# A change to a kernel

A Trainium2 kernel in Tile for eight cores. Each change is traced through the code before it is run; then its result is given, and at the end why.

## The inputs

From the reference program:

~~~python
D_MODEL = 2048
BATCH = 1
SEQ = 256
DEPTH = 1
CHUNK = 64
HEAD_DIM = 64
SWA_HEADS = (D_MODEL // 2) // HEAD_DIM
SWA_KV_HEADS = 2
SWA_GROUP = SWA_HEADS // SWA_KV_HEADS
WINDOW = 128
WINDOW_CHUNKS = WINDOW // CHUNK
BAND = WINDOW_CHUNKS * CHUNK
SB_HEADS = (D_MODEL // 2) // HEAD_DIM
SB_BLOCK = 128
NUM_BUCKETS = 32
MAX_DISTANCE = 128
W_QA = SWA_HEADS * HEAD_DIM
W_KVA = SWA_KV_HEADS * HEAD_DIM
W_SB = SB_HEADS * HEAD_DIM
MIX_WIDTH = W_QA + W_SB
IN_WIDTH = W_QA + 2 * W_KVA + 3 * W_SB
SPLITS = (W_QA, W_QA + W_KVA, W_QA + 2 * W_KVA, W_QA + 2 * W_KVA + W_SB, W_QA + 2 * W_KVA + 2 * W_SB)
D_FF = -(-8 * D_MODEL // (3 * 256)) * 256
N_MOD = 6
EPS = 1e-6
kernel_name = "hybrid_swa_sink_stickbreak_adaln_block"
_drawn_inputs = setup_float32
def setup_float32(seed: int = 0) -> dict:
    key = jax.random.key(0)
    ks = jax.random.split(key, 20)
    f32 = jnp.float32
    nrm = lambda k, shape, s: jax.random.normal(k, shape, f32) * s
    return {
        "x": nrm(ks[0], (BATCH, SEQ, D_MODEL), 1.0),
        "c": nrm(ks[1], (BATCH, D_MODEL), 1.0),
        "w_ada": nrm(ks[2], (DEPTH, D_MODEL, N_MOD * D_MODEL), 0.5 * D_MODEL ** -0.5),
        "b_ada": nrm(ks[3], (DEPTH, N_MOD * D_MODEL), 0.01),
        "g_mix": 1.0 + nrm(ks[4], (DEPTH, D_MODEL), 0.02),
        "w_in": nrm(ks[5], (DEPTH, D_MODEL, IN_WIDTH), D_MODEL ** -0.5),
        "b_in": nrm(ks[6], (DEPTH, IN_WIDTH), 0.02),
        "rel_bias": nrm(ks[7], (NUM_BUCKETS, SWA_HEADS), 0.5),
        "sinks": nrm(ks[8], (DEPTH, SWA_HEADS), 1.0),
        "g_out_a": 1.0 + nrm(ks[9], (DEPTH, W_QA), 0.02),
        "g_out_b": 1.0 + nrm(ks[10], (DEPTH, W_SB), 0.02),
        "w_o": nrm(ks[11], (DEPTH, MIX_WIDTH, D_MODEL), MIX_WIDTH ** -0.5),
        "b_o": nrm(ks[12], (DEPTH, D_MODEL), 0.02),
        "g_ffn": 1.0 + nrm(ks[13], (DEPTH, D_MODEL), 0.02),
        "w_gate": nrm(ks[14], (DEPTH, D_MODEL, D_FF), D_MODEL ** -0.5),
        "w_up": nrm(ks[15], (DEPTH, D_MODEL, D_FF), D_MODEL ** -0.5),
        "w_down": nrm(ks[16], (DEPTH, D_FF, D_MODEL), D_FF ** -0.5),
        "g_final": 1.0 + nrm(ks[17], (D_MODEL,), 0.02),
    }
def setup_float32(seed=0):
    import zlib
    import numpy as np
    out = dict(_drawn_inputs(seed))
    spreads = {}
    factors = {'b_ada': 3.798,
     'g_mix': 8.0,
     'b_in': 3.714,
     'sinks': 8.0,
     'g_out_a': 8.0,
     'g_out_b': 8.0,
     'b_o': 8.0,
     'g_ffn': 8.0,
     'g_final': 2.838}
    for name, (base, spread) in spreads.items():
        noise = np.random.default_rng([zlib.crc32(name.encode()), seed]).standard_normal(out[name].shape)
        drawn = base * np.exp(spread * noise) if base else spread * noise
        out[name] = __import__('jax').numpy.asarray(drawn.astype(out[name].dtype))
    for name, factor in factors.items():
        out[name] = (out[name] * factor).astype(out[name].dtype)
    return out
def setup_inputs():
    return {k: jnp.asarray(v).astype(jnp.bfloat16) for k, v in setup_float32(0).items()}
~~~

## The kernel

This version passes the check below.

~~~python
import math
import numpy as np
import ml_dtypes
import concourse.bass as bass
from concourse import mybir
BF = mybir.dt.bfloat16
F32 = mybir.dt.float32
F16 = mybir.dt.float16
AF = mybir.ActivationFunctionType
OP = mybir.AluOpType
AX = mybir.AxisListType
ALL = ("core_a", "core_b", "hbm")
EPS = 1e-6
def input_shard_spec():
    return {
        "x": (None, None, ALL),
        "g_mix": (None, ALL),
        "w_in": (None, ALL, None),
        "rel_bias": (None, ALL),
        "sinks": (None, ALL),
        "g_out_a": (None, ALL),
        "g_out_b": (None, ALL),
        "w_o": (None, None, ALL),
        "b_o": (None, ALL),
        "g_ffn": (None, ALL),
        "w_gate": (None, None, ALL),
        "w_up": (None, None, ALL),
        "w_down": (None, ALL, None),
        "g_final": (ALL,),
    }
def t5_bucket(rel):
    n = np.abs(rel)
    nf = np.maximum(n, 1).astype(np.float32)
    scale = np.float32(math.log(128 / 8))
    large = 8 + (np.log(nf / np.float32(8)) / scale * np.float32(8)).astype(np.int32)
    large = np.minimum(large, 15)
    return (rel > 0).astype(np.int32) * 16 + np.where(n < 8, n, large)
def build_consts():
    p = np.arange(128)
    c = {}
    c["ident"] = np.eye(128)
    c["flip"] = np.eye(128)[::-1]
    c["negtri"] = -(p[:, None] > p[None, :]).astype(np.float32)
    z = np.zeros((128, 136))
    z[p, 7 + (p % 16) * 8] = 1
    c["zsel"] = z
    c["ma"] = (p[:, None] // 8 == p[None, :] // 8).astype(np.float32)
    rel = np.arange(320) - 191
    er = np.zeros((32, 320))
    bucket = t5_bucket(rel)
    ok = (rel >= -127) & (rel <= 127)
    er[bucket[ok], np.arange(320)[ok]] = 1
    off, cols = {}, 0
    for k, v in c.items():
        off[k] = (cols, v.shape[1])
        cols += v.shape[1]
    return np.concatenate([c[k] for k in c], axis=1).astype(ml_dtypes.bfloat16), off, er.astype(ml_dtypes.bfloat16)
def kernel(tc, ins, outs):
    nc = tc.nc
    G = [list(range(8))]
    cnp, coff, enp = build_consts()
    cdram = nc.inline_tensor(cnp, name="consts")
    edram = nc.inline_tensor(enp, name="buckets")
    ET = mybir.EngineType
    from contextlib import ExitStack
    with ExitStack() as es:
        es.enter_context(tc.manual_schedule())
        sb = es.enter_context(tc.sbuf_pool(name="sb", bufs=1))
        pp = es.enter_context(tc.psum_pool(name="pp", bufs=8))
        dr = es.enter_context(tc.tile_pool(name="dr", bufs=1, space=bass.MemoryType.DRAM))
        sb4 = es.enter_context(tc.sbuf_pool(name="sb4", bufs=5))
        sbs = es.enter_context(tc.sbuf_pool(name="sbs", bufs=3))
        def T(shape, dt, name):
            return sb.tile(shape, dt, name=name)
        def TB(shape, dt, name):
            return sb4.tile(shape, dt, name=name, tag="big")
        def TS(shape, dt, name, tag):
            return sbs.tile(shape, dt, name=name, tag=tag)
        def bank(dt=F32):
            n = 512 if dt == F32 else 1024
            return pp.tile([128, n], dt, name="ps", tag="ps")
        def mm(out, lhsT, rhs, start, stop):
            nc.tensor.matmul(out, lhsT, rhs, start=start, stop=stop, skip_group_check=True)
        cst = T([128, cnp.shape[1]], BF, "cst")
        def C(name, lo=0, hi=None):
            o, n = coff[name]
            return cst[:, o + lo:o + (n if hi is None else hi)]
        ident = C("ident")
        warm = T([128, 512], BF, "warm")
        onesb = warm[:, 0:128]
        er = T([32, 320], BF, "er")
        x_own = T([128, 2, 256], BF, "x_own")
        ccol = T([128, 16], BF, "ccol")
        ada1 = [TB([128, 4, 2, 256], BF, f"ada1{q}") for q in range(4)]
        sbw = es.enter_context(tc.sbuf_pool(name="sbw", bufs=1))
        w_in = sbw.tile([128, 2, 4352], BF, name="w_in", tag="wA")
        ada2 = sbw.tile([128, 16, 3, 256], BF, name="ada2", tag="wbig")
        adag = T([128, 16, 256], BF, "adag")
        w_o = T([128, 16, 256], BF, "w_o")
        rows1 = T([14, 128], BF, "rows1")
        rows2 = T([9, 128], BF, "rows2")
        vrow = T([1, 192], BF, "vrow")
        relb = T([32, 2], BF, "relb")
        sink = T([128, 2], BF, "sink")
        st1_r = T([128, 8, 2], F32, "st1_r")
        rkv = T([128, 8, 256], F16, "rkv")
        rqa = T([128, 8, 256], F16, "rqa")
        rqs = T([128, 8, 256], F16, "rqs")
        rks = T([128, 8, 256], F16, "rks")
        rvs = T([128, 8, 256], F16, "rvs")
        og = [T([128, 8, 260], BF, f"og{t}") for t in range(2)]
        yg = [T([128, 8, 260], BF, f"yg{t}") for t in range(2)]
        x1r = [T([128, 256], BF, f"x1r{t}") for t in range(2)]
        gr = T([128, 256], BF, "gr")
        gt2a = T([128, 8, 256], BF, "gt2a")
        rD = [r[:].bitcast(BF).rearrange("p r f -> p (r f)") for r in (rks, rvs)]
        fin = [rqa[:].bitcast(BF), rqs[:].bitcast(BF)]
        recvs = [r[:] for r in (st1_r, rkv, rqa, rqs, rks, rvs, *og, *yg, *x1r, gr, gt2a)]
        NR = len(recvs)
        cc = es.enter_context(tc.collective(replica_groups=G, shared_outs=recvs, sems=NR + 12))
        sem_iter = iter(cc.sems)
        def bcast(dst, src, **kw):
            sem = next(sem_iter)
            inc = cc.remote_dma_broadcast_einops(dst, src, remote_sem=sem, **kw)
            cc.wait_inc(sem, inc, acquire=[dst])
        def gather(dst, src):
            bcast(dst, src, repeat="R p f -> S p R f")
        def gather_bits(dst, src):
            sem = next(sem_iter)
            I32 = mybir.dt.int32
            inc = cc.remote_dma_broadcast_einops(dst.bitcast(I32), src.bitcast(I32), remote_sem=sem, repeat="R p f -> S p R f")
            cc.wait_inc(sem, inc, acquire=[dst])
        def a2a_tok(dst, src, pat):
            bcast(dst, src, rearrange=pat, sizes={"S": 8})
        winv = ins["w_in"][0].rearrange("(b p) c -> p b c", p=128)
        nc.sync.dma_start(out=w_in[:, 0, 1280:2304], in_=winv[:, 0, 1280:2304])
        spid = nc.sync.partition_id()
        gpid = nc.gpsimd.partition_id()
        nc.scalar.dma_start(out=x_own[:], in_=ins["x"][0].rearrange("(t p) d -> p t d", p=128))
        nc.scalar.dma_start(out=ccol[:], in_=ins["c"][0].rearrange("(p k) -> p k", p=128))
        nc.scalar.dma_start(out=relb[:], in_=ins["rel_bias"][:, :])
        nc.scalar.dma_start(out=er[:], in_=edram[:, :])
        nc.scalar.dma_start(out=cst[:], in_=cdram[:, :])
        nc.scalar.preload_act_table_set("natural_log_exp_and_others")
        nc.vector.memset(warm[:], 1.0)
        wps = bank()
        def warm_up(n):
            for i in range(n):
                mm(wps[:], warm[:, 0:128], warm[:], True, True)
        warm_up(8)
        qaZ = T([128, 2, 256], F16, "qaZ")
        qsZ = T([128, 2, 256], F16, "qsZ")
        nc.vector.memset(qaZ[:], 0.0)
        nc.vector.memset(qsZ[:], 0.0)
        pn = T([128, 2, 2, 256], F16, "pn")
        nc.vector.memset(pn[:, 1, :, 0:64], 0.0)
        onesf = T([128, 128], F32, "onesf")
        nc.vector.memset(onesf[:], 1.0)
        nhalf = T([128, 2], F32, "nhalf")
        nc.vector.memset(nhalf[:], -0.5)
        epsc = T([128, 1], F32, "epsc")
        nc.vector.memset(epsc[:], EPS)
        st1 = T([128, 2], F32, "st1")
        for t in range(2):
            junk = TS([128, 256], F32, f"junkx{t}", "junk")
            nc.vector.scalar_tensor_tensor(out=junk[:], in0=x_own[:, t, :], scalar=1.0, in1=x_own[:, t, :], op0=OP.mult, op1=OP.mult, accum_out=st1[:, t:t + 1])
        cact = T([128, 16], F16, "cact")
        ce = T([128, 16], F32, "ce")
        nc.scalar.activation(out=ce[:], in_=ccol[:], func=AF.Exp, scale=-1.0)
        nc.vector.tensor_scalar(ce[:], ce[:], 1.0, None, OP.add)
        nc.vector.reciprocal(out=ce[:], in_=ce[:])
        nc.vector.tensor_tensor(out=cact[:], in0=ce[:], in1=ccol[:], op=OP.mult)
        cactf = T([128, 16], F32, "cactf")
        nc.vector.tensor_tensor(out=cactf[:], in0=ce[:], in1=ccol[:], op=OP.mult)
        ones16 = T([128, 128], F16, "ones16")
        nc.vector.memset(ones16[:], 1.0)
        hist = []
        depth = [4]
        SYNC = mybir.DependencyInfo(mybir.DependencyClass.Sync, mybir.DependencyReason.DATA)
        def ld(out, in_):
            i = nc.sync.dma_start(out=out, in_=in_)
            if len(hist) >= depth[0]:
                tc.add_manual_dep(i.ins, hist[-depth[0]].ins.name, SYNC, reason="prefetch depth")
            hist.append(i)
        adav = ins["w_ada"][0].rearrange("(p k) (j c) -> p k j c", p=128, j=6)
        for q in range(4):
            for j in range(2):
                ld(ada1[q][:, :, j, :], adav[:, 4 * q:4 * q + 4, j, bass.ds(spid * 256, 256)])
        trow = T([1, 320, 2], BF, "trow")
        for h in range(2):
            ps = bank()
            mm(ps[0:1, 0:320], relb[:, h:h + 1], er[:], True, True)
            nc.vector.tensor_copy(out=trow[:, :, h], in_=ps[0:1, 0:320])
        warm_up(3)
        skew = dr.tile([640], BF, name="skew")
        nc.sync.dma_start(out=skew[:].rearrange("(p f) -> p f", p=1), in_=trow[:].rearrange("p u h -> p (u h)"))
        for lo, hi in ((1280, 2304), (2304, 3328), (1024, 1280), (0, 1024), (3328, 4352)):
            if hi - lo > 256:
                for b in range(2):
                    if lo != 1280 or b:
                        ld(w_in[:, b, lo:hi], winv[:, b, lo:hi])
            else:
                ld(w_in[:, :, lo:hi], winv[:, :, lo:hi])
                bsk = T([128, 192, 2], BF, "bsk")
                nc.sync.dma_start(out=bsk[:].rearrange("p k h -> p (k h)"), in_=bass.AP(skew[:].tensor, skew[:].offset, [[2, 128], [1, 384]]))
        def ld_ada2(j):
            for q in range(4):
                ld(ada2[:, 4 * q:4 * q + 4, j, :], adav[:, 4 * q:4 * q + 4, 2 + j, bass.ds(spid * 256, 256)])
        def r2(ap):
            return ap.rearrange("o (b p) -> (o b) p", p=128)
        gq = nc.gpsimd
        badv = ins["b_ada"][0].rearrange("(j c) -> j c", j=6)
        gq.dma_start(out=rows1[0:2, :], in_=r2(ins["g_mix"][:, :]))
        for b in range(2):
            gq.dma_start(out=rows1[2 + 6 * b:8 + 6 * b, :], in_=badv[:, bass.ds(gpid * 256 + 128 * b, 128)])
        gather(st1_r[:], st1[:])
        kv = gpid // 4
        bq = ins["b_in"][0]
        b3 = bq[1280:4352].rearrange("(j c) -> j c", j=3)
        gq.dma_start(out=rows2[0:3, :], in_=b3[:, bass.ds(gpid * 128, 128)])
        gq.dma_start(out=rows2[3:4, :], in_=ins["b_in"][:, bass.ds(gpid * 128, 128)])
        gq.dma_start(out=rows2[4:5, 0:64], in_=ins["b_in"][:, bass.ds(kv * 64 + 1024, 64)])
        gq.dma_start(out=rows2[4:5, 64:128], in_=ins["b_in"][:, bass.ds(kv * 64 + 1024, 64)])
        gq.dma_start(out=vrow[:, 0:64], in_=ins["b_in"][:, bass.ds(kv * 64 + 1152, 64)])
        gq.dma_start(out=vrow[:, 64:192], in_=ins["b_in"][:, bass.ds(gpid * 128 + 3328, 128)])
        gq.dma_start(out=rows2[5:6, :], in_=ins["g_out_a"][:, :])
        gq.dma_start(out=rows2[6:7, :], in_=ins["g_out_b"][:, :])
        gq.dma_start(out=rows2[7:9, :], in_=r2(ins["g_ffn"][:, :]))
        gq.dma_start(out=sink[:], in_=ins["sinks"][:, :].to_broadcast([128, 2]))
        bo_row = T([1, 256], BF, "bo_row")
        gq.dma_start(out=bo_row[:], in_=ins["b_o"][:, :])
        gsend = T([128, 256], BF, "gsend")
        gt2 = T([128, 256], BF, "gt2")
        grow = T([1, 256], BF, "grow")
        gq.dma_start(out=grow[:], in_=ins["b_ada"][:, bass.ds(gpid * 256 + 5 * 2048, 256)])
        def late_small():
            gq.dma_start(out=gsend[:], in_=ins["g_final"][:].unsqueeze(0).to_broadcast([128, 256]))
        def cast(src, dt, name):
            t = T([128, 128], dt, name)
            nc.vector.tensor_copy(out=t[:], in_=src)
            return t
        ident16 = cast(ident, F16, "ident16")
        negtri16 = cast(C("negtri"), F16, "negtri16")
        negones16 = T([128, 128], F16, "negones16")
        nc.vector.memset(negones16[:], -1.0)
        mneg = T([128, 128], BF, "mneg")
        nc.vector.tensor_tensor(out=mneg[:], in0=C("negtri"), in1=ident, op=OP.subtract)
        nc.vector.tensor_scalar(mneg[:], mneg[:], 30000.0, None, OP.mult)
        selk = T([128, 2, 64], F16, "selk")
        nc.vector.tensor_copy(out=selk[:], in_=C("ident", 0, 64).unsqueeze(1).to_broadcast([128, 2, 64]))
        identf = cast(ident, F32, "identf")
        maf = cast(C("ma"), F32, "maf")
        def rstd_of(ssq, n, name, w):
            ms = T([128, w], F32, name + "_ms")
            r = T([128, w], F32, name + "_r")
            nc.vector.tensor_scalar(ms[:], ssq, 1.0 / n, EPS, OP.mult, OP.add)
            nc.gpsimd.tensor_tensor(out=r[:], in0=ms[:], in1=nhalf[:, 0:w], op=OP.pow)
            return r
        def rstd_act(ssq, n, name, w):
            r = T([128, w], F32, name + "_r")
            nc.scalar.activation(out=r[:], in_=ssq, func=AF.Ln, scale=1.0 / n, bias=epsc[:, 0:1])
            nc.scalar.activation(out=r[:], in_=r[:], func=AF.Exp, scale=-0.5)
            return r
        def bcast_cols(r, name):
            d = TS([128, 2, 128], BF, name + "_d", "junk")
            nc.vector.tensor_scalar(d[:, 0, :], identf[:], r[:, 0:1], None, OP.mult)
            nc.vector.scalar_tensor_tensor(out=d[:, 1, :], in0=identf[:], scalar=r[:, 0:1], in1=d[:, 0, :], op0=OP.mult, op1=OP.subtract)
            ps = bank()
            for i in range(2):
                mm(ps[:, 0:128], onesb, d[:, i, :], i == 0, i == 1)
            o = T([128, 128], F32, name + "_b")
            nc.scalar.copy(out=o[:], in_=ps[:, 0:128])
            return o
        ssx = T([128, 2], F32, "ssx")
        nc.vector.tensor_reduce(out=ssx[:], in_=st1_r[:].rearrange("p r s -> p s r"), axis=AX.X, op=OP.add)
        rx = rstd_act(ssx[:], 2048, "rx", 2)
        xn = T([128, 2, 256], F16, "xn")
        for t in range(2):
            nc.vector.tensor_scalar(xn[:, t, :], x_own[:, t, :], rx[:, t:t + 1], None, OP.mult)
        mp1 = bank()
        def mod1(q, j):
            for b in range(2):
                for k in range(4 * q, 4 * q + 4):
                    mm(mp1[:, 2 * j + b:2 * j + b + 1], ada1[q][:, k - 4 * q, j, 128 * b:128 * b + 128], cact[:, k:k + 1], q == 0 and j == 0 and b == 0 and k == 0, k == 15)
        for q in range(2):
            for j in range(2):
                mod1(q, j)
                warm_up(1)
        xnp = bank(F16)
        for t in range(2):
            for b in range(2):
                nc.tensor.transpose(xnp[:, b * 256 + t * 128:b * 256 + t * 128 + 128], xn[:, t, b * 128:b * 128 + 128], ident16[:])
        c1p = bank(BF)
        nc.tensor.transpose(c1p[:, 0:14], rows1[:], ident[0:14, 0:14])
        cv1 = T([128, 14], F32, "cv1")
        nc.vector.tensor_copy(out=cv1[:], in_=c1p[:, 0:14])
        for q in range(2, 4):
            for j in range(2):
                mod1(q, j)
                warm_up(1 if q + j < 4 else 4)
        sh1 = T([128, 2], F32, "sh1")
        A1 = T([128, 2], F32, "A1")
        bad = cv1[:, 2:14].rearrange("p (b j) -> p j b", j=6)
        nc.vector.tensor_tensor(out=sh1[:], in0=mp1[:, 0:2], in1=bad[:, 0, :], op=OP.add)
        nc.vector.tensor_tensor(out=A1[:], in0=mp1[:, 2:4], in1=bad[:, 1, :], op=OP.add)
        nc.vector.scalar_tensor_tensor(out=A1[:], in0=A1[:], scalar=1.0, in1=cv1[:, 0:2], op0=OP.add, op1=OP.mult)
        hT = T([128, 2, 256], F16, "hT")
        for b in range(2):
            nc.vector.tensor_scalar(hT[:, b, :], xnp[:, b * 256:b * 256 + 256], A1[:, b:b + 1], sh1[:, b:b + 1], OP.mult, OP.add)
        bm = T([128, 2, 192], BF, "bm")
        for h in range(2):
            nc.gpsimd.tensor_copy(out=bm[:, h, :], in_=bsk[:, :, h])
        nc.gpsimd.memset(bm[0:64, :, 0:64], -1e30)
        nc.gpsimd.memset(bm[64:128, :, 128:192], -1e30)
        ev = [0]
        def evac(out, in_):
            ev[0] += 1
            if ev[0] % 2 == 1:
                return nc.vector.tensor_copy(out=out, in_=in_)
            return nc.scalar.copy(out=out, in_=in_)
        PROJ = {"qa": 0, "qs": 1280, "ks": 2304, "vs": 3328}
        PDST = {"qa": rqa, "qs": rqs, "ks": rks, "vs": rvs}
        stile = {}
        def proj(nm, parts=range(4)):
            base = PROJ[nm]
            if nm not in stile:
                stile[nm] = TB([128, 8, 256], F16, "s" + nm)
            s = stile[nm]
            for i in parts:
                ps = bank()
                for u in range(2):
                    for b in range(2):
                        c0 = base + 128 * (2 * i + u)
                        mm(ps[:, 256 * u:256 * u + 256], w_in[:, b, c0:c0 + 128], hT[:, b, :], u == 0 and b == 0, b == 1)
                last = evac(s[:, 2 * i:2 * i + 2, :].rearrange("p s f -> p (s f)"), ps[:])
            if i == 3:
                bcast(PDST[nm][:], s[:], rearrange="R p S f -> S p R f")
            return last
        proj("qs")
        proj("ks", (0, 1))
        wkv = T([128, 2, 2, 128], BF, "wkv")
        for j in range(2):
            nc.vector.tensor_copy(out=wkv[:, :, :, 64 * j:64 * j + 64], in_=w_in[:, :, 1024 + 128 * j:1152 + 128 * j].rearrange("p b (h c) -> p b h c", h=2))
        proj("ks", (2, 3))
        skv = TB([128, 8, 256], F16, "skv")
        kvs = T([128, 2, 256], F16, "kvs")
        ps = bank()
        for h in range(2):
            for b in range(2):
                mm(ps[:, 256 * h:256 * h + 256], wkv[:, b, h, :], hT[:, b, :], h == 0 and b == 0, b == 1)
        evac(kvs[:, 0, :], ps[:, 0:256])
        evac(kvs[:, 1, :], ps[:, 256:512])
        for h in range(2):
            nc.vector.tensor_copy(out=skv[:, 4 * h:4 * h + 4, :], in_=kvs[:, h, :].unsqueeze(1).to_broadcast([128, 4, 256]))
        bcast(rkv[:], skv[:], rearrange="R p S f -> S p R f")
        proj("qa")
        gate_ins = proj("vs")
        c2p = bank(BF)
        nc.tensor.transpose(c2p[:, 0:9], rows2[:], ident[0:9, 0:9])
        cv2 = T([128, 9], F32, "cv2")
        nc.vector.tensor_copy(out=cv2[:], in_=c2p[:, 0:9])
        q8 = T([128, 2], F32, "q8")
        for i in range(2):
            nc.vector.tensor_scalar(q8[:, i:i + 1], cv2[:, 3 * i:3 * i + 1], 0.125, None, OP.mult)
        def mod_mm(src, ps=None, ks=range(16)):
            first = ps is None
            if first:
                ps = bank()
            for b in range(2):
                for k in ks:
                    mm(ps[:, b:b + 1], src[:, k, 128 * b:128 * b + 128], cact[:, k:k + 1], first and b == 0 and k == 0, k == 15)
            return ps
        def mod_add(ps, j, name):
            o = T([128, 2], F32, name)
            nc.vector.tensor_tensor(out=o[:], in0=ps[:, 0:2], in1=bad[:, j, :], op=OP.add)
            return o
        def mod_col(src, j, name):
            return mod_add(mod_mm(src), j, name)
        def mod_rows(src, j, name, out, acc=None):
            ps = mod_mm(src, acc)
            yield
            col = mod_add(ps, j, name + "_c")
            d = TS([128, 2, 128], out.dtype, name + "_d", "junk")
            for b in range(2):
                nc.gpsimd.tensor_scalar(d[:, b, :], ident, col[:, b:b + 1], None, OP.mult)
            yield
            ps = bank()
            mm(ps[:, 0:256], onesb, d[:].rearrange("p w f -> p (w f)"), True, True)
            nc.scalar.copy(out=out, in_=ps[:, 0:256])
            yield
        def psum_sum(lhsT, r, ps):
            for R in range(8):
                mm(ps[:, 0:256], lhsT, r[:, R, :], R == 0, R == 7)
        def tree(r):
            for n in (4, 2, 1):
                nc.vector.tensor_tensor(out=r[:, 0:n, :], in0=r[:, 0:n, :], in1=r[:, n:2 * n, :], op=OP.add)
        def zero_padded_q(dst, r, col, act):
            ps = bank()
            psum_sum(ident, r, ps)
            if act:
                for h in range(2):
                    p = slice(64 * h, 64 * h + 64)
                    nc.scalar.activation(out=dst[p, h, :], in_=ps[p, 0:256], func=AF.Identity, bias=q8[p, col // 3:col // 3 + 1], scale=0.125)
            else:
                for h in range(2):
                    p = slice(64 * h, 64 * h + 64)
                    nc.vector.tensor_scalar(dst[p, h, :], ps[p, 0:256], cv2[p, col:col + 1], 0.125, OP.add, OP.mult)
        depth[0] = 4
        after_vs = len(hist)
        ld_ada2(0)
        tc.add_manual_dep(hist[after_vs].ins, gate_ins.ins.name, SYNC, reason="exchanges first")
        wov = ins["w_o"][0].rearrange("(k p) c -> p k c", p=128)
        for q in range(4):
            ld(w_o[:, 4 * q:4 * q + 4, :], wov[:, 4 * q:4 * q + 4, :])
        tree(rkv)
        zero_padded_q(qsZ, rqs, 0, True)
        ps = bank()
        psum_sum(ident, rks, ps)
        ksT = T([128, 256], F16, "ksT")
        nc.scalar.activation(out=ksT[:], in_=ps[:, 0:256], func=AF.Identity, bias=cv2[:, 1:2])
        ps = bank()
        mm(ps[:, 0:256], selk[:].rearrange("p g c -> p (g c)"), rkv[:, 0, :], True, True)
        kkT = T([128, 256], F16, "kkT")
        nc.vector.tensor_scalar(kkT[:], ps[:, 0:256], cv2[:, 4:5], None, OP.add)
        zero_padded_q(qaZ, rqa, 3, False)
        az, zs, ls, sp = [], [], [], []
        def logits(t):
            nb = t + 1
            z = bank()
            for h in range(2):
                for kb in range(nb):
                    o = (h * nb + kb) * 128
                    mm(z[:, o:o + 128], ksT[:, 128 * kb:128 * kb + 128], qsZ[:, h, 128 * t:128 * t + 128], h == 0 and kb == 0, kb < t)
                    if kb == t:
                        mm(z[:, o:o + 128], ident, mneg[:], False, True)
            az.append(T([128, 256 * nb], F32, f"az{t}"))
            zs.append(z)
        def log_abs(t):
            e, z, n = az[t], zs[t], 256 * (t + 1)
            nc.scalar.activation(out=e[:], in_=z[:, 0:n], func=AF.Abs)
        def log_soft(t):
            e = az[t]
            nc.scalar.activation(out=e[:], in_=e[:], func=AF.Exp, scale=-1.0)
            nc.scalar.activation(out=e[:], in_=e[:], func=AF.Ln, bias=1.0)
        def softplus(t):
            for _ in softplus_parts(t):
                pass
        def softplus_parts(t):
            n = 256 * (t + 1)
            w = T([128, n], F16, f"sp{t}")
            nc.vector.scalar_tensor_tensor(out=w[:], in0=zs[t][:, 0:n], scalar=0.0, in1=az[t][:], op0=OP.max, op1=OP.add)
            yield
            u = T([128, n], F16, f"ls{t}")
            nc.vector.scalar_tensor_tensor(out=u[:], in0=zs[t][:, 0:n], scalar=0.0, in1=az[t][:], op0=OP.min, op1=OP.subtract)
            sp.append(w)
            ls.append(u)
            yield
        logits(0)
        log_abs(0)
        log_soft(0)
        logits(1)
        at = [None, None]
        def stick(t):
            nb = t + 1
            n = 256 * nb
            spv = sp[t][:].rearrange("p (h b f) -> p h b f", h=2, b=nb)
            ps = bank()
            mm(ps[:, 0:n], ident16[:], ls[t][:], True, False)
            for h in range(2):
                for kb in range(nb):
                    o = (h * nb + kb) * 128
                    mm(ps[:, o:o + 128], negtri16[:], spv[:, h, kb, :], False, kb == t)
                    if kb < t:
                        mm(ps[:, o:o + 128], negones16[:], spv[:, h, t, :], False, True)
            a = T([128, n], F16, f"a{t}")
            nc.scalar.activation(out=a[:], in_=ps[:, 0:n], func=AF.Exp)
            at[t] = a[:].rearrange("p (h b f) -> p h b f", h=2, b=nb)
        negsink = T([128, 2], F32, "negsink")
        nc.vector.tensor_scalar(negsink[:], sink[:], -1.0, None, OP.mult)
        sinkf = T([128, 2], F32, "sinkf")
        nc.vector.tensor_copy(out=sinkf[:], in_=sink[:])
        soft = [None, None]
        WIN = ((128, 0, 64), (192, 64, 0))
        lps = [None, None]
        def win_logits(t):
            nk, k0, c0 = WIN[t]
            lp = lps[t] = bank()
            for h in range(2):
                o = lp[:, 256 * h:256 * h + nk]
                mm(o, qaZ[:, h, 128 * t:128 * t + 128], kkT[:, k0:k0 + nk], h == 0, False)
            for h in range(2):
                mm(lp[:, 256 * h:256 * h + nk], C("flip"), bm[:, h, c0:192], False, True)
        def win_soft(t):
            nk, k0, c0 = WIN[t]
            lv = lps[t][:].rearrange("p (h k) -> p h k", h=2)[:, :, 0:nk]
            mx = T([128, 2], F32, f"mx{t}")
            nc.vector.tensor_reduce(out=mx[:], in_=lv, axis=AX.X, op=OP.max)
            nm = T([128, 2], F32, f"nm{t}")
            nc.vector.scalar_tensor_tensor(out=nm[:], in0=mx[:], scalar=-1.0, in1=negsink[:], op0=OP.mult, op1=OP.min)
            yield
            den = T([128, 2], F32, f"den{t}")
            es_ = T([128, 2], F32, f"es{t}")
            pf = T([128, 2, 192], F16, f"pf{t}")
            for h in range(2):
                nc.scalar.activation(out=pf[:, h, 0:nk], in_=lv[:, h, :], func=AF.Exp, bias=nm[:, h:h + 1], accum_out=den[:, h:h + 1])
            sd = T([128, 2], F32, f"sd{t}")
            nc.vector.tensor_tensor(out=sd[:], in0=sinkf[:], in1=nm[:], op=OP.add)
            nc.scalar.activation(out=es_[:], in_=sd[:], func=AF.Exp)
            soft[t] = (den, es_, pf)
            yield
        def normalize(t):
            nk, k0, c0 = WIN[t]
            den, es_, pf = soft[t]
            rd = T([128, 2], F32, f"rd{t}")
            nc.vector.tensor_tensor(out=rd[:], in0=den[:], in1=es_[:], op=OP.add)
            nc.vector.reciprocal(out=rd[:], in_=rd[:])
            nc.vector.tensor_scalar(pn[:, t, 0, k0:k0 + nk], pf[:, 0, 0:nk], rd[:, 0:1], None, OP.mult)
            nc.vector.tensor_scalar(pn[:, t, 1, k0:k0 + nk], pf[:, 1, 0:nk], rd[:, 1:2], None, OP.mult)
        vps = [None, None]
        vv = [None, None]
        def v_sum(tt):
            ps = vps[tt] = bank()
            mm(ps[:, 0:64], rkv[:, 0, 128 * tt:128 * tt + 128], ident[:, 64:128], True, False)
            for R in range(8):
                mm(ps[:, 64:192], rvs[:, R, 128 * tt:128 * tt + 128], ident, False, False)
            mm(ps[:, 0:192], onesb[0:1, :], vrow[:], False, True)
        def v_copy(tt):
            vv[tt] = T([128, 192], F16, f"vv{tt}")
            (nc.scalar.copy if tt else nc.vector.tensor_copy)(out=vv[tt][:], in_=vps[tt][:, 0:192])
        win_logits(0)
        soft0 = win_soft(0)
        next(soft0)
        softplus(0)
        log_abs(1)
        next(soft0)
        v_sum(0)
        win_logits(1)
        stick(0)
        v_copy(0)
        v_sum(1)
        normalize(0)
        log_soft(1)
        osend = [T([128, 260], BF, f"osend{t}") for t in range(2)]
        sqs = {}
        def probs_t(t):
            nb = t + 1
            tp = bank(F16)
            for h in range(2):
                for kb in range(nb):
                    o = (h * nb + kb) * 128
                    nc.tensor.transpose(tp[:, o:o + 128], pn[:, t, h, 128 * kb:128 * kb + 128], ident16[:])
            pT = T([128, 2, nb, 128], F16, f"pT{t}")
            nc.vector.tensor_copy(out=pT[:].rearrange("p h b f -> p (h b f)"), in_=tp[:, 0:256 * nb])
            return pT
        vsl = lambda kb, h: vv[kb][:, 64 + 64 * h:128 + 64 * h]
        val = lambda kb, h: vv[kb][:, 0:64]
        def attn_v(t, w1, w0):
            nb = t + 1
            ps = [bank(), bank()]
            for which, v, w in ((1, vsl, w1), (0, val, w0)):
                for h in range(2):
                    for kb in range(nb):
                        mm(ps[which][64 * h:64 * h + 64, 0:128], v(kb, h), w[:, h, kb, :], kb == 0, kb == nb - 1)
            sq = sqs[t] = T([128, 256], BF, f"sq{t}")
            nc.scalar.activation(out=sq[:, 128:256], in_=ps[1][:, 0:128], func=AF.Square)
            nc.scalar.mul(out=osend[t][:, 128:256], in_=ps[1][:, 0:128], mul=cv2[:, 6:7])
            raw = T([128, 128], F16, f"raw{t}")
            nc.vector.tensor_copy(out=raw[:], in_=ps[0][:, 0:128])
            nc.vector.tensor_tensor(out=sq[:, 0:128], in0=raw[:], in1=raw[:], op=OP.mult)
            nc.vector.tensor_scalar(osend[t][:, 0:128], raw[:], cv2[:, 5:6], None, OP.mult)
        def o_send(t):
            stp = lps[t][:, 510:512]
            for w in (1, 0):
                mm(stp[:, w:w + 1], sqs[t][:, 128 * w:128 * w + 128], onesb[:, 0:1], False, True)
            i = nc.vector.tensor_copy(out=osend[t][:, 256:260].bitcast(F32), in_=stp)
            gather_bits(og[t][:], osend[t][:])
            return i
        gt1 = T([128, 256], F16, "gt1")
        pT0 = probs_t(0)
        soft1 = win_soft(1)
        next(soft1)
        attn_v(0, at[0], pT0)
        next(soft1)
        send0 = o_send(0)
        softplus(1)
        gt1_fill = mod_rows(ada2[:, :, 0, :], 2, "gt1", gt1[:], lps[0][:, 508:510])
        next(gt1_fill)
        next(gt1_fill)
        v_copy(1)
        stick(1)
        normalize(1)
        pT1 = probs_t(1)
        attn_v(1, at[1], pT1)
        depth[0] = 3
        gated = len(hist)
        ld_ada2(2)
        tc.add_manual_dep(hist[gated + 1].ins, send0.ins.name, SYNC, reason="exchanges first")
        ld_ada2(1)
        ysend = [T([128, 260], BF, f"ysend{t}") for t in range(2)]
        for b in range(2):
            nc.gpsimd.memset(ysend[0][:, 129 * b + 128:129 * b + 129], 0.0)
        x1t, wps_o = [], []
        def wo_mm(t, lo, hi):
            if lo == 0:
                wps_o.append((bank(), bank()))
            for i in range(lo, hi):
                w, R = divmod(i, 8)
                mm(wps_o[t][w][:, 0:256], og[t][:, R, 128 * w:128 * w + 128], w_o[:, i, :], R == 0, R == 7)
        ros = []
        def wo_stats(t):
            so = T([128, 2], F32, f"so{t}")
            nc.vector.tensor_reduce(out=so[:], in_=og[t][:, :, 256:260].bitcast(F32).rearrange("p r s -> p s r"), axis=AX.X, op=OP.add)
            ros.append(rstd_act(so[:], 1024, f"ro{t}", 2))
        def wo_evac(t):
            wp, ro = wps_o[t], ros[t]
            ta = TS([128, 256], F16, f"ta{t}", "junk")
            nc.vector.scalar_tensor_tensor(out=ta[:], in0=wp[0][:, 0:256], scalar=ro[:, 0:1], in1=gt1[:], op0=OP.mult, op1=OP.mult)
            nc.vector.tensor_tensor(out=ta[:], in0=ta[:], in1=xb[:, t, :], op=OP.add)
            tb = TS([128, 256], F16, f"tb{t}", "junk")
            nc.vector.scalar_tensor_tensor(out=tb[:], in0=wp[1][:, 0:256], scalar=ro[:, 1:2], in1=gt1[:], op0=OP.mult, op1=OP.mult)
            x1 = T([128, 256], BF, f"x1_{t}")
            nc.vector.tensor_tensor(out=x1[:], in0=ta[:], in1=tb[:], op=OP.add)
            jk = TS([128, 256], F32, f"jq{t}", "junk")
            nc.scalar.activation(out=jk[:], in_=x1[:], func=AF.Square, accum_out=ysend[t][:, 258:260].bitcast(F32))
            x1t.append(x1)
        def y_scale(t):
            x1 = x1t[t]
            tp = bank(BF)
            for b in range(2):
                nc.tensor.transpose(tp[:, 128 * b:128 * b + 128], x1[:, 128 * b:128 * b + 128], ident)
            nc.vector.tensor_scalar(ysend[t][:, 0:128], tp[:, 0:128], A2[:, 0:1], None, OP.mult)
            i = nc.vector.tensor_scalar(ysend[t][:, 129:257], tp[:, 128:256], A2[:, 1:2], None, OP.mult)
            return i
        wo_mm(0, 0, 4)
        o_send(1)
        next(gt1_fill)
        wo_stats(0)
        xb = TB([128, 2, 256], F16, "xb")
        gbo = T([128, 256], F16, "gbo")
        bop = bank()
        mm(bop[:, 0:256], onesb[0:1, :], bo_row[:], True, True)
        nc.vector.tensor_tensor(out=gbo[:], in0=gt1[:], in1=bop[:, 0:256], op=OP.mult)
        for t in range(2):
            nc.vector.tensor_tensor(out=xb[:, t, :], in0=gbo[:], in1=x_own[:, t, :], op=OP.add)
        wo_mm(0, 4, 16)
        a2p = mod_mm(ada2[:, :, 2, :])
        wo_evac(0)
        A2 = mod_add(a2p, 4, "A2")
        nc.vector.scalar_tensor_tensor(out=A2[:], in0=A2[:], scalar=1.0, in1=cv2[:, 7:9], op0=OP.add, op1=OP.mult)
        wo_stats(1)
        wo_mm(1, 0, 5)
        y0 = y_scale(0)
        gather_bits(yg[0][:], ysend[0][:])
        wo_mm(1, 5, 16)
        sh2p = mod_mm(ada2[:, :, 1, :], None, range(12))
        mod_mm(ada2[:, :, 1, :], sh2p, range(12, 16))
        wo_evac(1)
        y_scale(1)
        y1 = nc.vector.tensor_tensor(out=ysend[1][:, 0:258].rearrange("p (b f) -> p b f", b=2)[:, :, 128], in0=sh2p[:, 0:2], in1=bad[:, 3, :], op=OP.add)
        gather_bits(yg[1][:], ysend[1][:])
        warm_up(5)
        gv = ins["w_gate"][0].rearrange("(k p) c -> p k c", p=128)
        uv = ins["w_up"][0].rearrange("(k p) c -> p k c", p=128)
        wgu = []
        first_gu = len(hist)
        for c, (lo, n, tag, kq) in enumerate(((0, 256, "wA", 4), (256, 448, "wB", 2))):
            wc = sbw.tile([128, 16, 2 * n], BF, name=f"wgu{c}", tag=tag)
            for q in range(16 // kq):
                if c and q == 4:
                    for a in range(4):
                        ld(adag[:, 4 * a:4 * a + 4, :], adav[:, 4 * a:4 * a + 4, 5, bass.ds(spid * 256, 256)])
                for v, o in ((gv, 0), (uv, n)):
                    ld(wc[:, kq * q:kq * q + kq, o:o + n], v[:, kq * q:kq * q + kq, lo:lo + n])
            wgu.append(wc)
            depth[0] = 4
        tc.add_manual_dep(hist[first_gu].ins, y0.ins.name, SYNC, reason="exchanges first")
        tc.add_manual_dep(hist[first_gu + 2].ins, y1.ins.name, SYNC, reason="exchanges first")
        wrem = sbw.tile([128, 16, 128], BF, name="wrem", tag="wrem")
        def wgu_block(k, j, g):
            if j < 2:
                return wgu[0][:, k, 256 * g + 128 * j:256 * g + 128 * j + 128]
            if j < 5:
                return wgu[1][:, k, 448 * g + 128 * (j - 2):448 * g + 128 * (j - 2) + 128]
            return wrem[:, k, :]
        wd = sbw.tile([128, 6, 2048], BF, name="wd", tag="wbig")
        dv = ins["w_down"][0]
        depth[0] = 4
        for lo, n in ((0, 1024), (1024, 1024)):
            for j in range(6):
                P = 128 if j < 5 else 64
                ld(wd[0:P, j, lo:lo + n], dv[128 * j:128 * j + P, lo:lo + n])
        nc.scalar.preload_act_table_set("silu_and_others")
        bias = T([128, 6, 2], F32, "bias")
        fT = [T([128, 6, 128], BF, f"fT{t}") for t in range(2)]
        for t in range(2):
            nc.gpsimd.memset(fT[t][64:128, 5, :], 0.0)
        gub = {}
        def gu_mm(t, j, ks):
            w = 128 + t
            if (t, j) not in gub:
                gub[t, j] = bank()
            ps = gub[t, j]
            for g in range(2 if j < 5 else 1):
                for k in ks:
                    mm(ps[:, 256 * g:256 * g + w], wgu_block(k, j, g), yg[t][:, k // 2, 129 * (k % 2):129 * (k % 2) + w], g == 0 and k == 0, k == 15)
        def token_scale(t):
            sy = T([128, 1], F32, f"sy{t}")
            nc.vector.tensor_reduce(out=sy[:], in_=yg[t][:, :, 258:260].bitcast(F32).rearrange("p r s -> p s r"), axis=AX.X, op=OP.add)
            return bcast_cols(rstd_of(sy[:], 2048, f"rf{t}", 1), f"rs{t}")
        pend = []
        def gu_flush(n):
            while len(pend) > n:
                t, j, P, gu = pend.pop(0)
                nc.vector.scalar_tensor_tensor(out=fT[t][0:P, j, :], in0=gu[0:P, 1, :], scalar=bias[0:P, j, 1:2], in1=gu[0:P, 0, :], op0=OP.add, op1=OP.mult)
        def gu_evac(t, j):
            ps = gub[t, j]
            if t == 1:
                if j < 5:
                    nc.scalar.copy(out=bias[:, j, :], in_=ps[:].rearrange("p (g f) -> p g f", g=2)[:, :, 128])
                else:
                    nc.scalar.copy(out=bias[:, j, 0:1], in_=ps[:, 128:129])
                    nc.scalar.copy(out=bias[0:64, j, 1:2], in_=ps[64:128, 128:129])
            r = rs[t]
            gu = TS([128, 2, 128], F32, f"gu{t}{j}", "gu")
            if j < 5:
                P = 128
                nc.vector.tensor_tensor(out=gu[:], in0=ps[:].rearrange("p (g f) -> p g f", g=2)[:, :, 0:128], in1=r[:].unsqueeze(1).to_broadcast([128, 2, 128]), op=OP.mult)
            else:
                P = 64
                nc.vector.tensor_tensor(out=gu[0:64, 0, :], in0=ps[0:64, 0:128], in1=r[0:64, :], op=OP.mult)
                nc.vector.tensor_tensor(out=gu[0:64, 1, :], in0=ps[64:128, 0:128], in1=r[64:128, :], op=OP.mult)
            nc.scalar.activation(out=gu[0:P, 0, :], in_=gu[0:P, 0, :], func=AF.Silu, bias=bias[0:P, j, 0:1])
            pend.append((t, j, P, gu))
            gu_flush(1)
        rs = [None, None]
        def c0(t, q):
            for j in (0, 1):
                gu_mm(t, j, range(4 * q, 4 * q + 4))
        c0(0, 0)
        c0(1, 0)
        c0(0, 1)
        rs[0] = token_scale(0)
        c0(1, 1)
        c0(0, 2)
        rs[1] = token_scale(1)
        c0(1, 2)
        for j in (0, 1):
            for t in (1, 0):
                gu_mm(t, j, range(12, 16))
            for t in (1, 0):
                gu_evac(t, j)
        for q in range(8):
            for g in range(2):
                nc.gpsimd.tensor_copy(out=wrem[:, 2 * q:2 * q + 2, 64 * g:64 * g + 64], in_=wgu[1][:, 2 * q:2 * q + 2, 448 * g + 384:448 * g + 448])
        nc.gpsimd.memset(wd[64:128, 5, :], 0.0)
        gacc = T([128, 256], F32, "gacc")
        gacc16 = T([128, 256], F16, "gacc16")
        nc.vector.tensor_scalar(gacc[:], adag[:, 0, :], cactf[:, 0:1], None, OP.mult)
        for k in range(1, 16):
            o = gacc16 if k == 15 else gacc
            nc.vector.scalar_tensor_tensor(out=o[:], in0=adag[:, k, :], scalar=cactf[:, k:k + 1], in1=gacc[:], op0=OP.mult, op1=OP.add)
        for q in range(6):
            for t in (1, 0):
                for j in range(2, 6):
                    gu_mm(t, j, (2 * q, 2 * q + 1))
        for t in (1, 0):
            for j in range(2, 6):
                gu_mm(t, j, range(12, 16))
                gu_evac(t, j)
                if t == 1 and j == 5:
                    gps = bank()
                    mm(gps[:, 0:256], ones16[:], gacc16[:], True, False)
                    mm(gps[:, 0:256], onesb[0:1, :], grow[:], False, True)
                    nc.scalar.copy(out=gt2[:], in_=gps[:, 0:256])
                    gather(gt2a[:], gt2[:])
                    late_small()
        gu_flush(0)
        nc.scalar.preload_act_table_set("natural_log_exp_and_others")
        pD = {t: TB([128, 2048], BF, f"pD{t}") for t in (1, 0)}
        def down(t, n, pieces, mid=None):
            w = 512 // pieces
            for u in range(pieces):
                c = slice(512 * n + w * u, 512 * n + w * u + w)
                ps = bank()
                for j in range(6):
                    mm(ps[:, 0:w], fT[t][:, j, :], wd[:, j, c], j == 0, j == 5)
                    if mid and j == 1:
                        mid()
                nc.vector.tensor_tensor(out=pD[t][:, c], in0=ps[:, 0:w], in1=gt2a[:].rearrange("p r f -> p (r f)")[:, c], op=OP.mult)
        def d_send(t, lo, hi):
            c = slice(lo, hi)
            a2a_tok(rD[t][:, c], pD[t][:, c], "R (S a) f -> S (R a) f")
        def d_sum(t):
            ps = bank()
            mm(ps[:, 0:256], ident, x1r[t][:], True, False)
            for o in range(8):
                mm(ps[:, 0:256], C("zsel", 7 - o, 135 - o), rD[t][:, 256 * o:256 * o + 256], False, o == 7)
            jk = TS([128, 256], F32, f"jk{t}", "junk")
            s2 = T([128, 1], F32, f"s2_{t}")
            nc.scalar.activation(out=jk[:], in_=ps[:, 0:256], func=AF.Square, accum_out=s2[:])
            x2 = T([128, 256], F32, f"x2_{t}")
            nc.vector.tensor_tensor(out=x2[:], in0=ps[:, 0:256], in1=gr[:], op=OP.mult)
            return x2, s2
        def d_rstd(t, s2):
            ps = bank()
            mm(ps[:, 0:1], maf[:], s2[:], True, True)
            return rstd_act(ps[:, 0:1], 2048, f"r2_{t}", 1)
        def d_out(t, x2, r, parts):
            fo = T([128, 256], BF, f"fo{t}")
            nc.scalar.mul(out=fo[:], in_=x2[:], mul=r[:, 0:1])
            w = 128 // parts
            for u in range(parts):
                p = slice(w * u, w * u + w)
                gather(fin[t][p], fo[p])
            for u in range(parts):
                p = slice(w * u, w * u + w)
                (nc.sync, nc.scalar)[u % 2].dma_start(
                    out=outs[0][0][128 * t:128 * t + 128, :].rearrange("(S a) (o f) -> (a o) S f", S=8, o=8)[p],
                    in_=fin[t][p],
                )
        for n in range(4):
            down(1, n, 2 if n == 3 else 1)
            if n:
                d_send(1, 0 if n == 1 else 512 * n, 512 * n + 512)
            if n == 1:
                for u in range(2):
                    a2a_tok(x1r[u][:], x1t[u][:], "R (S a) f -> S (a R) f")
                a2a_tok(gr[:], gsend[:], "R (S a) f -> S (a R) f")
        one = {}
        def sum_one():
            one["x2"], one["s2"] = d_sum(1)
        def rstd_one():
            one["r"] = d_rstd(1, one["s2"])
        down(0, 0, 1)
        down(0, 1, 1, sum_one)
        d_send(0, 0, 1024)
        rstd_one()
        d_out(1, one["x2"], one["r"], 1)
        down(0, 2, 1)
        d_send(0, 1024, 1536)
        down(0, 3, 2)
        d_send(0, 1536, 1792)
        d_send(0, 1792, 2048)
        x2, s2 = d_sum(0)
        d_out(0, x2, d_rstd(0, s2), 4)
~~~

## The check

Each version is built for the chip and then run in the instruction-level simulator with its race detector on. The run must end, and the outputs must be finite and agree with the reference within bounds. A version can fail by a data race, a semaphore race, a deadlock, NaN or inf, wrong values, a read of memory that it has not written, or a refusal by the build. The simulator fills memory that was never written with NaN and refuses most reads of bytes that still belong to an earlier tile. Tile gives a tile its slot at its first write; tiles of one tag take their slots in the order in which the code first writes them, while other ready work may be reordered; a deadlock over slots is found when the kernel is built.

## Change 1, to the kernel above

~~~diff
--- before.py
+++ after.py
@@ -112,12 +112,12 @@
         yg = [T([128, 8, 260], BF, f"yg{t}") for t in range(2)]
         x1r = [T([128, 256], BF, f"x1r{t}") for t in range(2)]
         gr = T([128, 256], BF, "gr")
-        gt2a = T([128, 8, 256], BF, "gt2a")
+        gt2a = rkv[0:1].bitcast(BF)
         rD = [r[:].bitcast(BF).rearrange("p r f -> p (r f)") for r in (rks, rvs)]
         fin = [rqa[:].bitcast(BF), rqs[:].bitcast(BF)]
-        recvs = [r[:] for r in (st1_r, rkv, rqa, rqs, rks, rvs, *og, *yg, *x1r, gr, gt2a)]
+        recvs = [r[:] for r in (st1_r, rkv, rqa, rqs, rks, rvs, *og, *yg, *x1r, gr)]
         NR = len(recvs)
-        cc = es.enter_context(tc.collective(replica_groups=G, shared_outs=recvs, sems=NR + 12))
+        cc = es.enter_context(tc.collective(replica_groups=G, shared_outs=recvs, sems=NR + 13))
         sem_iter = iter(cc.sems)
         def bcast(dst, src, **kw):
             sem = next(sem_iter)
@@ -230,7 +230,7 @@
         bo_row = T([1, 256], BF, "bo_row")
         gq.dma_start(out=bo_row[:], in_=ins["b_o"][:, :])
         gsend = T([128, 256], BF, "gsend")
-        gt2 = T([128, 256], BF, "gt2")
+        gt2 = T([1, 256], BF, "gt2")
         grow = T([1, 256], BF, "grow")
         gq.dma_start(out=grow[:], in_=ins["b_ada"][:, bass.ds(gpid * 256 + 5 * 2048, 256)])
         def late_small():
@@ -666,7 +666,7 @@
         for c, (lo, n, tag, kq) in enumerate(((0, 256, "wA", 4), (256, 448, "wB", 2))):
             wc = sbw.tile([128, 16, 2 * n], BF, name=f"wgu{c}", tag=tag)
             for q in range(16 // kq):
-                if c and q == 4:
+                if c and q == 3:
                     for a in range(4):
                         ld(adag[:, 4 * a:4 * a + 4, :], adav[:, 4 * a:4 * a + 4, 5, bass.ds(spid * 256, 256)])
                 for v, o in ((gv, 0), (uv, n)):
@@ -749,10 +749,10 @@
                 gu_mm(t, j, range(12, 16))
             for t in (1, 0):
                 gu_evac(t, j)
+        nc.gpsimd.memset(wd[64:128, 5, :], 0.0)
         for q in range(8):
             for g in range(2):
                 nc.gpsimd.tensor_copy(out=wrem[:, 2 * q:2 * q + 2, 64 * g:64 * g + 64], in_=wgu[1][:, 2 * q:2 * q + 2, 448 * g + 384:448 * g + 448])
-        nc.gpsimd.memset(wd[64:128, 5, :], 0.0)
         gacc = T([128, 256], F32, "gacc")
         gacc16 = T([128, 256], F16, "gacc16")
         nc.vector.tensor_scalar(gacc[:], adag[:, 0, :], cactf[:, 0:1], None, OP.mult)
@@ -763,17 +763,22 @@
             for t in (1, 0):
                 for j in range(2, 6):
                     gu_mm(t, j, (2 * q, 2 * q + 1))
+        gps = bank()
+        mm(gps[0:1, 0:256], ones16[:, 0:1], gacc16[:], True, False)
+        mm(gps[0:1, 0:256], onesb[0:1, 0:1], grow[:], False, True)
+        nc.scalar.copy(out=gt2[:], in_=gps[0:1, 0:256])
+        gather(gt2a, gt2[:])
+        late_small()
+        gt2b = TB([128, 2048], BF, "gt2b")
         for t in (1, 0):
             for j in range(2, 6):
                 gu_mm(t, j, range(12, 16))
                 gu_evac(t, j)
-                if t == 1 and j == 5:
+                if t == 0:
+                    n = j - 2
                     gps = bank()
-                    mm(gps[:, 0:256], ones16[:], gacc16[:], True, False)
-                    mm(gps[:, 0:256], onesb[0:1, :], grow[:], False, True)
-                    nc.scalar.copy(out=gt2[:], in_=gps[:, 0:256])
-                    gather(gt2a[:], gt2[:])
-                    late_small()
+                    mm(gps[:], onesb[0:1, :], gt2a.rearrange("p r f -> p (r f)")[:, 512 * n:512 * n + 512], True, True)
+                    nc.scalar.copy(out=gt2b[:, 512 * n:512 * n + 512], in_=gps[:])
         gu_flush(0)
         nc.scalar.preload_act_table_set("natural_log_exp_and_others")
         pD = {t: TB([128, 2048], BF, f"pD{t}") for t in (1, 0)}
@@ -786,7 +791,7 @@
                     mm(ps[:, 0:w], fT[t][:, j, :], wd[:, j, c], j == 0, j == 5)
                     if mid and j == 1:
                         mid()
-                nc.vector.tensor_tensor(out=pD[t][:, c], in0=ps[:, 0:w], in1=gt2a[:].rearrange("p r f -> p (r f)")[:, c], op=OP.mult)
+                nc.vector.tensor_tensor(out=pD[t][:, c], in0=ps[:, 0:w], in1=gt2b[:, c], op=OP.mult)
         def d_send(t, lo, hi):
             c = slice(lo, hi)
             a2a_tok(rD[t][:, c], pD[t][:, c], "R (S a) f -> S (R a) f")
~~~

### Trace

1. Hunks in order.
 - `gt2a` becomes `rkv[0:1].bitcast(BF)`, a [1, 8, 256] view of partition 0 of `rkv`. It leaves `recvs`, and `sems` goes from `NR + 12` to `NR + 13`.
 - `gt2` shrinks to [1, 256].
 - The `adag` loads move from `q == 4` to `q == 3` in the `wgu[1]` load loop.
 - The `wd[64:128, 5, :]` memset moves ahead of the `wrem` copies on GpSimd.
 - The `gps` matmuls, the `gt2` copy, the gather and `late_small()` move out of the last loop to just before it, with one output partition. `gt2b`, tag "big", is new. Four new `gps` banks broadcast `gt2a` into it in the `t == 0` trips.
 - `down` multiplies by `gt2b[:, c]`.

2. Semaphore count. The old list is `st1_r, rkv, rqa, rqs, rks, rvs` (6), `og` 2, `yg` 2, `x1r` 2, `gr`, `gt2a`: 14, plus 12 = 26. The new list is 13, plus 13 = 26. Every `bcast` takes its own `next(sem_iter)`, and the number of calls is unchanged. Closed.

3. The `rkv` alias across cores. Could a peer's gather land in partition 0 of `rkv` while this core still reads it? The local readers are `tree(rkv)`, the `selk` matmul for `kkT`, and `rkv[:, 0, ...]` in `v_sum(0)` and `v_sum(1)`. The values from `v_sum` pass through `vv` into `attn_v`, then `osend`, then `og`. A peer's `gt2` send needs its `gps` matmuls, which stand in the PE stream after `wo_mm` (waiting for `og` from every core) and after the `gu_mm` calls reading `yg`. A peer therefore sends only after all cores finished both `v_sum` reads. `kkT` feeds `win_logits`, which also precedes `osend`. Closed by the `og` wait in front of `wo_mm`.

4. The shape of the new send. `gt2[:]` is [1, 256] BF and `gt2a` is [1, 8, 256], so "R p f -> S p R f" has p = 1, R = 8, f = 256. Partition slices of a receive buffer are already used in `gather(fin[t][p], fo[p])`. `rkv` is F16, the same 2 bytes as BF, so the bitcast keeps the shape, and the bytes lie inside the shared `rkv[:]`. Nothing printed shows a lower limit on p.

5. The new matmul operands. `ones16[:, 0:1]` with `gacc16` gives M = 1, N = 256, F16 on both sides; `onesb[0:1, 0:1]` with `grow[:]` gives K = 1, M = 1. The first has start True, the second start False on the same columns, so the sum is the modulation row plus its bias. `onesb[0:1, :]` with 512 columns of `gt2a` gives [128, 512] F32, exactly one 2 KiB bank, within the Trainium skill's limit of one bank per matmul output (the page on PSUM). Column 512n of the flattened view is r = 2n, matching the old `gt2a` flattening that `pD` columns used. Values close.

6. The moved loads and memset. `adag` has its own buffer, and `ld` only chains on older entries of `hist`; placing four entries two loads earlier makes no cycle. `wd[64:128, 5, :]` is disjoint from the load of `wd[0:64, 5, ...]`, and `wd` is first written by `ld` in both versions. Its slot needs `ada2` released, whose last reader is the `sh2p` matmul chain, long before. Closed.

7. `gt2b` in tag "big", 5 slots. Order of tiles: four `ada1`, `sqs`, `sks`, `skv`, `sqa`, `svs`, `xb`, `gt2b`, `pD1`, `pD0`. When `gt2b` is first written, every earlier one has been read for the last time: `xb` in `wo_evac(1)`, the send tiles by exchanges consumed long before. `gt2b`, `pD1` and `pD0` together need three of five. Closed.

8. PSUM slots at the moved `gps`. `pp` has `bufs=8`, and all `bank()` tiles share tag "ps". The loop `for q in range(6): for t in (1, 0): for j in range(2, 6): gu_mm(t, j, ...)` opens a bank for each new key. Trip q = 0: (1,2), (1,3), (1,4), (1,5), (0,2), (0,3), (0,4), (0,5), eight tiles. Trip q = 3 writes k = 6, 7 into the same eight. Trip q = 5 writes k = 10, 11. None has been evacuated, since `gu_evac` for j ≥ 2 occurs only in the later loop, and k = 12..15 are still missing. Live tiles: 8 of 8.

9. Now `gps = bank()` with `mm(gps[0:1, 0:256], ones16[:, 0:1], gacc16[:], True, False)` is a ninth tile. Can some slot be free? `wps` had its last use in `warm_up(5)`; the (t, 0) and (t, 1) tiles were evacuated before the loop, and their slots are among those taken by the eight. The one-partition shape does not help: a `bank()` tile is still [128, 512] F32, a full 2 KiB bank, and there are only eight. The ninth tile must wait for (1,2), whose last reader is in `gu_evac(1, 2)`.

10. Does that release depend on work behind the waiting matmul? `gu_evac(1, 2)` reads `gub[1, 2]`, which is complete only after `gu_mm(1, 2, range(12, 16))`. Those matmuls stand after the `gps` matmul in the PE stream. The kernel runs under `tc.manual_schedule()`, and the printed interleaving of `warm_up`, generator parts and matmuls is written as a fixed order per engine. With PE in that order, `gps` waits for the evacuation, the evacuation waits for k = 12..15, and those wait behind `gps`: a cycle. It involves no other core and no timing.

11. In the earlier placement, `if t == 1 and j == 5` came after `gu_evac(1, 2)` through `gu_evac(1, 5)` were written, so freed slots existed without anything behind `gps`. The only escape now is a reordering that puts the k = 12..15 matmuls of (1,2) ahead of `gps`; they write an already open tile, so first-write order would not forbid it. The meaning of `manual_schedule` is not printed, which leaves that small doubt.

12. The four later `gps` banks at `t == 0`: at j = 2 the four t = 1 tiles and (0,2) have readers already written, so slots come free from earlier work. `gu_flush(1)` delays only reads of the SBUF tile `gu`, not of PSUM. The scalar copy into `gt2b` waits for the gather, which needs `gps` only. Closed.

13. Weighing. Aliasing, semaphores, shapes and the "big" tag close. The ninth bank at step 9 is met at build, on every schedule that keeps the PE order. The forecast is a deadlock over PSUM slots, with reordering as the only way past it.

Verdict before the run: it deadlocks (chance of passing: 10 in 100).

### Result

The version deadlocked.

~~~text
concourse.bass_interp.DeadlockException: Deadlock detected!
Tile ps_1369 (needed by I-1370, InstMatmult from kernel.py::83) is waiting for a slot of tag 'ps' (without tag= or offset=, a tile's tag is its name) of pool 'pp' (bufs=8); all of that tag's slots are held by ps_1193, ps_1198, ps_1203, ps_1208, ps_1211, ps_1216, ps_1221, ps_1226.
If the tiles on a line above must be live at the same time, raise bufs= for their tag or give some of them another tag.
Core 0, ins I-1371, InstMatmult from kernel.py::83 deadlocked waiting for instruction I-1370, InstMatmult from kernel.py::83 to start in instruction I-1371
Core 0, ins I-1372, InstTensorCopy from kernel.py::769 deadlocked waiting for instruction I-1371, InstMatmult from kernel.py::83 to complete in instruction I-1372
Core 0, ins I-1373, InstRemoteDMABroadcastHostgenTriggerAnt from kernel.py::124 deadlocked waiting for instruction I-1372, InstTensorCopy from kernel.py::769 to complete in instruction I-1373
Core 0, ins I-1374, InstRemoteWaitInc from kernel.py::125 deadlocked waiting for instruction I-1373, InstRemoteDMABroadcastHostgenTriggerAnt from kernel.py::124 to complete in instruction I-1374
Core 0, ins I-1375, InstDMACopy from kernel.py::237 deadlocked waiting for instruction I-1374, InstRemoteWaitInc from kernel.py::125 to start in instruction I-1375
Core 0, ins I-1377, InstMatmult from kernel.py::83 deadlocked waiting for instruction I-1371, InstMatmult from kernel.py::83 to start in instruction I-1377
Core 0, ins I-1381, InstMatmult from kernel.py::83 deadl
~~~

## Trying a fix

Steps 8 to 10 found it. `ps_1369`, needed by I-1370, is the moved `gps`; the eight holders `ps_1193` to `ps_1226` are the open `gub` tiles, matching `bufs=8`. A repair can use columns already held: `gub[0, 5]` leaves 256:512 unused, so the early send can stay where it is.

~~~diff
--- before.py
+++ after.py
@@ -764,8 +764,8 @@
                 for j in range(2, 6):
                     gu_mm(t, j, (2 * q, 2 * q + 1))
-        gps = bank()
-        mm(gps[0:1, 0:256], ones16[:, 0:1], gacc16[:], True, False)
-        mm(gps[0:1, 0:256], onesb[0:1, 0:1], grow[:], False, True)
-        nc.scalar.copy(out=gt2[:], in_=gps[0:1, 0:256])
+        gps = gub[0, 5]
+        mm(gps[0:1, 256:512], ones16[:, 0:1], gacc16[:], False, False)
+        mm(gps[0:1, 256:512], onesb[0:1, 0:1], grow[:], False, True)
+        nc.scalar.copy(out=gt2[:], in_=gps[0:1, 256:512])
         gather(gt2a, gt2[:])
         late_small()
~~~

No ninth bank is opened. The k = 0 matmul of `gub[0, 5]` cleared the whole bank's written-bits and later ones set only columns 0:128, so the first start=False matmul overwrites 256:512 and the second adds; the partial sums in 0:128 keep their bits. The `t == 0` banks follow evacuations already possible. What remains is risk the deadlock may have hidden: the one-partition gather and the `rkv` alias under the race detector. Both look ordered through `og`. Chance of passing: 84 in 100.

The patched version passed the check.

The pass confirms that the matmul pair can write spare columns of an open bank, and the patch cures the fault: no ninth slot is asked for, and the early one-partition gather stays. The patched version was not run on a chip. It gives up a separate bank, so the last four k of `gub[0, 5]` wait for the copy into `gt2`. By the code, the spare columns of `gub[1, 5]` should also serve; that was not run.

## Why change 1 failed

A tile of tag "ps" keeps its slot until all its accesses are done; that is Tile's rule, and the eight slots come from `bufs=8` in the code. Before the change, `if t == 1 and j == 5` put `gps` behind `gu_evac(1, 2)` to `gu_evac(1, 5)`, so slots came free through evacuations whose matmuls stood ahead of it. After the change, the eight open `gub` tiles hold every slot, and their k = 12..15 matmuls stand behind `gps`. That the `k == 0` matmul cleared the written-bits of the whole bank is stated by the Trainium skill's page on PSUM.

On a chip. The build stops while the instructions are being ordered, so no program exists and nothing reaches a chip.

The trace in hindsight. Steps 8 to 10 decided it. Step 12 is false where it says that the gather "needs `gps` only": a reader of `gt2a` waits for the pushes of all eight cores, and each send also needs the copy into `gt2`, behind `gacc16` and `grow`.

Steps 10 and 11 rested on the unprinted meaning of `manual_schedule`; the result settles that the later matmuls were not moved ahead of `gps`. Step 4's one-partition send, step 3's alias and step 2's 26 semaphores are kept in the patched version, and the check found nothing against them. No second fault showed.

To carry over. When a block that opens a PSUM tile is moved ahead of the evacuations in a manually scheduled kernel, count the tiles of that tag still open there, and check whether the matmuls that complete them stand behind the new one.
